# A change to a kernel

A Trainium2 kernel in raw Bass. Each change is traced through the code before it is run; then its result is given, and at the end why.

## The inputs

From the reference program:

~~~python
D_MODEL = 1024
BATCH = 1
SEQ = 512
DEPTH = 1
A_HEADS = 8
A_HEAD_DIM = 64
A_WIDTH = A_HEADS * A_HEAD_DIM
IDX_HEADS = 8
IDX_DIM = 32
TOPK_MAX = 256
DSA_BLOCK = 64
S5_WIDTH = 512
S5_GROUP = 16
S5_GROUPS = S5_WIDTH // S5_GROUP
S5_STATE = 64
DT_MIN = 0.001
DT_MAX = 0.1
GLA_HEADS = 4
GLA_DK = 64
GLA_DV = 128
GLA_QK = GLA_HEADS * GLA_DK
GLA_VW = GLA_HEADS * GLA_DV
GLA_RANK = 16
GLA_TAU = 16.0
GLA_CHUNK = 64
N_BRANCH = 3
BRANCH_WIDTH = 512
D_FF = 2816
CONV_W = 3
EPS = 1e-6
IN_SPLITS = (A_WIDTH, A_WIDTH, A_WIDTH,
             IDX_HEADS * IDX_DIM, IDX_DIM, IDX_HEADS,
             S5_WIDTH,
             GLA_QK, GLA_QK, GLA_VW, GLA_VW,
             GLA_RANK,
             N_BRANCH * D_MODEL)
D_IN = sum(IN_SPLITS)
kernel_name = 'hybrid_gated_dsa_s5_gla_trunk'
~~~

The reference program's inputs, by name, type and shape:

~~~text
x: float32 [1, 512, 1024]
c: float32 [1, 1024]
mix_mod_w: float32 [1, 1024, 3072]
mix_mod_b: float32 [1, 3072]
mix_pre_g: float32 [1, 1024]
mix_post_g: float32 [1, 1024]
w_in: float32 [1, 1024, 6968]
s5_lam_re: float32 [1, 32, 64]
s5_lam_im: float32 [1, 32, 64]
s5_log_dt: float32 [1, 32]
s5_b_re: float32 [1, 32, 64, 16]
s5_b_im: float32 [1, 32, 64, 16]
s5_c_re: float32 [1, 32, 16, 64]
s5_c_im: float32 [1, 32, 16, 64]
s5_d: float32 [1, 512]
s5_w_glu: float32 [1, 512, 1024]
gla_w_gate: float32 [1, 16, 256]
gla_b_gate: float32 [1, 256]
gla_norm_g: float32 [1, 4, 128]
w_branch: float32 [1, 3, 512, 1024]
w_out: float32 [1, 1024, 1024]
ffn_mod_w: float32 [1, 1024, 3072]
ffn_mod_b: float32 [1, 3072]
ffn_pre_g: float32 [1, 1024]
ffn_post_g: float32 [1, 1024]
ffn_w_up: float32 [1, 1024, 5632]
ffn_conv_w: float32 [1, 3, 5632]
ffn_conv_b: float32 [1, 5632]
ffn_w_down: float32 [1, 2816, 1024]
~~~

## The kernel

This version passes the check below. Parts that the changes do not touch are left out, as marked.

~~~python
from contextlib import ExitStack
import math
import concourse.bass as bass
from concourse import mybir
F32 = mybir.dt.float32
F32R = mybir.dt.float32r
U32 = mybir.dt.uint32
ALU = mybir.AluOpType
ACT = mybir.ActivationFunctionType
AX = mybir.AxisListType
P = 128
T = 512
D = 1024
NT = T // P
NK = D // P
HA, DH = 8, 64
HI, DI = 8, 32
TOPK = min(256, T // 4)
BW = 512
NB = BW // P
NBR = 3
SG, SP_, SN = 32, 16, 64
GP = SG // 2
L = P // SP_
NM = T // L
GH, GDK, GDV, GC = 4, 64, 128, 64
NC = T // GC
RANK = 16
TAU = 16.0
FF = 2816
NF = FF // P
EPS = 1e-6
BIG = 1.0e30
TAKEN = -3.4e38
NEVER = -3.3e38
C_AQ, C_AK, C_AV, C_IQ, C_IK, C_IW = 0, 512, 1024, 1536, 1792, 1824
C_U, C_GQ, C_GK, C_GV, C_GR, C_LR, C_GL = 1832, 2344, 2600, 2856, 3368, 3880, 3896
V_MB, V_PRE, V_POST, V_C, V_SD, V_GB, V_GN, V_FMB, V_FPRE, V_FPOST = 0, 24, 32, 40, 48, 52, 54, 58, 82, 90
V_CW, V_CB, V_LR, V_LI, V_N = 98, 230, 274, 290, 306
RING = 3
SW = 256
def count_up(parts):
    at, n = {}, 0
    for name, uses in parts:
        at[name] = n
        n += uses
    return at
SLAB = count_up([("mod", 8), ("iq", 1), ("u", 2), ("q", 2), ("k", 2), ("v", 2), ("modg", 4), ("gq", 1), ("gk", 1),
                 ("gv", 2), ("gr", 2), ("glu", 2), ("merge", 24), ("out", 4), ("up", 22), ("down", 11), ("end", 0)])
PARTS = ((0, 0), (0, 1), (1, 0))
ACC = count_up([("x", NK), ("iq", 2), ("ik", 1), ("lr", 1), ("iw", 1), ("u", 4), ("q", 4), ("k", 4), ("v", 4),
                ("gq", 2), ("gk", 2), ("gv", 4), ("gr", 4), ("glu", 8), ("merge", 48), ("out", 8), ("up", 44),
                ("down", 4), ("xo", 8)])
SIDE = count_up([("vec", 1), ("ctr", 2), ("mod", 1), ("dots", 24), ("w1", 8), ("lag", 2), ("shift", 8), ("state", 4),
                 ("modg", 1), ("y", 4), ("z", 2), ("att", 64), ("ya", 4), ("kt", 2), ("kv", 4), ("gatt", 4),
                 ("o", 4), ("ot", 4), ("fmod", 12), ("down", 3)])
SLOW = count_up([("rms0", 1), ("pv", 4), ("rms1", 1), ("rms2", 1), ("down", 1), ("rms3", 1)])
def s_use(i):
    return SIDE["att"] + max(2 * i - 1, 0)
def pt_use(i):
    return SIDE["att"] + min(2 * i + 2, 2 * NT * HA - 1)
DOWN_ORDER = (7, 0, 1, 2, 3, 4, 5, 6)
class Steps:
    def __init__(self, eng, sem):
        self.eng, self.sem, self.n = eng, sem, 0
    def do(self, ins):
        ins.then_inc(self.sem, 1)
        self.n += 1
    def settle(self):
        self.eng.wait_ge(self.sem, self.n)
def trunk_kernel(nc, x, c, mix_mod_w, mix_mod_b, mix_pre_g, mix_post_g, w_in, s5_lam_re, s5_lam_im, s5_log_dt,
# ... lines 72 to 75 left out
    with ctx:
        def sb(name, shape, dt=F32):
            return ctx.enter_context(nc.sbuf_tensor(name, shape, dt))
        def sem(name):
            return ctx.enter_context(nc.semaphore(name))
        def sems(name, n):
            return [sem(f"{name}{i}") for i in range(n)]
        with ExitStack() as early:
            def region(stack, name, shape, dt=F32):
                return stack.enter_context(nc.sbuf_tensor(name, shape, dt))
# ... lines 86 to 102 left out
        fmod_slab = sb("fmod_slab", [P, NK, SW])
# ... lines 104 to 115 left out
        vT = sb("vT", [P, V_N])
        ident = sb("ident", [P, P])
        wide = sb("wide", [P, (L - 1) * SP_ + P])
        mean = sb("mean", [P, P])
        chunkmask = sb("chunkmask", [P, P])
        csil = sb("csil", [P, NK])
        mod = sb("mod", [P, 24])
        fmod = sb("fmod", [P, 24])
        pre = sb("pre", [P, NK])
        post = sb("post", [P, NK])
# ... lines 126 to 136 left out
        sc = sb("sc", [P, 28, GP])
        gemv = sb("gemv", [P, 2, SW])
        bank = [ctx.enter_context(nc.psum_tensor(f"bank{i}", [P, 512], F32)) for i in range(8)]
        x_keep = nc.dram_tensor("x_keep", (P, NK, T), F32).ap()
        u_dram = nc.dram_tensor("u_dram", (SG, SP_, L, NM), F32).ap()
        y_dram = nc.dram_tensor("y_dram", (SG, SP_, L, NM), F32).ap()
        def tiles(region, n):
            return region.rearrange("p (a t) -> p a t", a=n)
# ... lines 145 to 147 left out
        xtok = a_w1t[:, 0:4096].rearrange("p (a d) -> p a d", a=NT)
        xT = tiles(a_w1, NK)
        sq = tiles(a_wk[:, 0:1024], 2)
        rb = a_wk[:, 1024:1536]
# ... lines 152 to 158 left out
        w1 = a_w1.rearrange("p (c g n) -> p c g n", c=2, g=GP)
# ... lines 160 to 168 left out
        lag = a_s5[:, 2048:2560]
        crow = a_q[:, 0:1024].rearrange("p (c r d n) -> p c r d n", c=2, r=4, d=2)
        gq, gk, cum, e1 = (tiles(a_w1[:, 1024 * i:1024 * i + 1024], 2) for i in range(4))
# ... lines 172 to 176 left out
        gatt = a_tmp.rearrange("p (h t q) -> p h t q", h=GH, t=NT)
# ... lines 178 to 187 left out
        slab_in = sems("slab_in", RING)
        slab_used = sem("slab_used")
# ... lines 190 to 196 left out
        fmod_in = sem("fmod_in")
        gemv_k = sem("gemv_k")
        acc_done = sem("acc_done")
        acc_out = sems("acc_out", 4)
        side_done = sem("side_done")
        side_out = sems("side_out", 3)
# ... lines 203 to 205 left out
        x_in, vec_in, c_in, b_in, dt_in, small_in = (sem(n) for n in (
            "x_in", "vec_in", "c_in", "b_in", "dt_in", "small_in"))
        x_kept, x_back, u_store, ub_in, y_store, y_in, out_st = (sem(n) for n in (
            "x_kept", "x_back", "u_store", "ub_in", "y_store", "y_in", "out_st"))
        consts = sem("consts")
# ... lines 211 to 213 left out
        c_sig, c_silu = sem("c_sig"), sem("c_silu")
        mod_ready, post_ready = sem("mod_ready"), sem("post_ready")
        hx, h_ready = sem("hx"), sem("h_ready")
# ... lines 217 to 234 left out
        def acc(n):
            return bank[n % 4]
        def side(n):
            return bank[4 + n % 3]
        slow = bank[7]
        def acc_read(eng, n):
            eng.wait_ge(acc_done, n + 1)
        def acc_copied(eng, n):
            eng.wait_ge(acc_out[n % 4], n // 4 + 1)
        def side_read(eng, n):
            eng.wait_ge(side_done, n + 1)
        def side_copied(eng, n):
            eng.wait_ge(side_out[n % 3], n // 3 + 1)
        def slow_read(eng, n):
            eng.wait_ge(slow_done, n + 1)
        def slow_copied(eng, n):
            eng.wait_ge(slow_out, n + 1)
        def down_bank(m):
            if m < 4:
                return acc(ACC["down"] + m)
            return side(SIDE["down"] + m - 4) if m < 7 else slow
        def slab_k(s, cols=SW):
            return ring[:, s % RING, :].rearrange("p (k n) -> p k n", n=cols)
        def rows(w):
            return w.rearrange("(k p) n -> p k n", p=P)
        def split_no(s):
            return s - SLAB["merge"]
        block = ctx.enter_context(nc.Block())
        def o_part(b):
            return og[:, 2 * (b // 2):2 * (b // 2) + 2, :].rearrange("p t (h d e) -> p t d h e", h=2, d=2)[:, :, b % 2]
        @block.sync
        def _(sp):
            def load(s, view, src):
                if s >= RING:
                    sp.wait_ge(slab_used, s - RING + 1)
                sp.dma_start(view, src).then_inc(slab_in[s % RING], 16)
            def slabs(name, w, col, n):
                for j in range(n):
                    load(SLAB[name] + j, slab_k(SLAB[name] + j), rows(w[:, col + SW * j:col + SW * j + SW]))
            def half_slabs(name, w, col):
                for j in range(2):
                    load(SLAB[name] + j, slab_k(SLAB[name] + j, BW), rows(w[BW * j:BW * j + BW, col:col + BW]))
            win = w_in[0]
            slabs("mod", mix_mod_w[0], 0, 8)
            slabs("iq", win, C_IQ, 1)
            slabs("u", win, C_U, 2)
            slabs("q", win, C_AQ, 2)
            slabs("k", win, C_AK, 2)
            half_slabs("v", win, C_AV)
            slabs("modg", mix_mod_w[0], 2 * D, 4)
            slabs("gq", win, C_GQ, 1)
            slabs("gk", win, C_GK, 1)
            half_slabs("gv", win, C_GV)
            slabs("gr", win, C_GR, 2)
            for j in range(2):
                load(SLAB["glu"] + j, slab_k(SLAB["glu"] + j, BW), rows(s5_w_glu[0][:, BW * j:BW * j + BW]))
            for n in range(SIDE["o"], SIDE["o"] + 4):
                side_read(sp, n)
            with sp.Fori(1, 3) as it:
                for step in range(6):
                    jj, i = step // NBR, step % NBR
                    for m, (w, kt, col) in enumerate(((win, NK, C_GL + D * i), (w_branch[0, i], NB, 0))):
                        s = SLAB["merge"] + 2 * step + m
                        sp.wait_ge(slab_used, it * 12 + (s - RING + 1 - 12))
                        sp.dma_start(slab_k(s)[:, 0:kt, :], rows(w[:, bass.ds(it * (2 * SW) + (col + SW * (jj - 2)), SW)])
                                     ).then_inc(slab_in[s % RING], 16)
                    sp.wait_ge(gemv_k, it * (6 * NK) + NK * (step - 6 + 1))
                    sp.dma_start(fmod_slab[:, :, :], rows(ffn_mod_w[0][:, bass.ds(it * (6 * SW) + SW * (step - 6), SW)])
                                 ).then_inc(fmod_in, 16)
            slabs("out", w_out[0], 0, 4)
            up = ffn_w_up[0]
            with sp.Fori(0, 3) as it:
                for m in range(6):
                    s, half, pair = SLAB["up"] + m, m % 2, m // 2
                    at = sp.snap(it * (3 * SW) + (FF * half + SW * pair))
                    free = sp.snap(it * 6 + (s - RING + 1))
                    sp.wait_ge(slab_used, free)
                    sp.dma_start(slab_k(s), rows(up[:, bass.ds(at, SW)])).then_inc(slab_in[s % RING], 16)
            for m in range(18, 22):
                s, col = SLAB["up"] + m, FF * (m % 2) + SW * (m // 2)
                load(s, slab_k(s), rows(up[:, col:col + SW]))
            for j in range(NF // 2):
                s = SLAB["down"] + j
                load(s, slab_k(s, D), rows(ffn_w_down[0][2 * P * j:2 * P * j + 2 * P, :]))
            for tt in range(NT):
                for half in range(2):
                    acc_copied(sp, ACC["xo"] + 2 * tt + half)
                sp.dma_start(out[0, P * tt:P * tt + P, :], xo[:, tt, :]).then_inc(out_st, 16)
            sp.wait_ge(out_st, 16 * NT)
        @block.gpsimd
        def _(pool):
            st = Steps(pool, gstep)
            small = rows(w_in[0])
            for half in range(2):
                for cc, w in enumerate((s5_c_re, s5_c_im)):
                    pool.dma_start(crow[:, cc, :, half, :],
                                   w[0].rearrange("(r g) p n -> (g p) r n", r=4)).then_inc(c_in, 16)
            for cc, w in enumerate((s5_b_re, s5_b_im)):
                pool.dma_start(brow[:, cc, :, :], w[0].rearrange("(g d) n p -> (d n) g p", d=2)).then_inc(b_in, 16)
            for at, col, n in ((4 * DI, C_IW, HI), (4 * DI + HI, C_LR, RANK), *((DI * r, C_IK, DI) for r in range(4))):
                pool.dma_start(wsmall[:, :, at:at + n], small[:, :, col:col + n]).then_inc(small_in, 16)
            pool.dma_start(wgate[:, :], gla_w_gate[0]).then_inc(small_in, 16)
            st.do(pool.memset(ident[:, :], 0.0))
            st.do(pool.memset(wide[:, :], 0.0))
            st.do(pool.memset(chunkmask[:, :], 1.0))
            pool.memset(mean[:, :], 1.0 / D).then_inc(consts, 1)
            st.settle()
            for m, width in ((ident, P), (wide, (L - 1) * SP_ + P)):
# ... lines 343 to 348 left out
            for k in range(NK - 4, NK):
                acc_copied(pool, ACC["x"] + k)
            pool.dma_start(x_keep, xT).then_inc(x_kept, 16)
            pool.wait_ge(s5_pow, 1)
            side_copied(pool, SIDE["ctr"])
# ... lines 354 to 411 left out
            cols = vT[:, V_CW:V_CW + 8 * NF].rearrange("p (j h n) -> p j h n", j=4, h=2)
# ... lines 413 to 424 left out
        def _(act):
            st = Steps(act, astep)
            def copy(dst, src, signal, scale=1.0):
                act.activation(dst, src, ACT.Copy, scale=scale).then_inc(signal, 1)
            def acc_copy(n, dst, src=None, scale=1.0):
                acc_read(act, n)
                copy(dst, acc(n)[:, :] if src is None else src, acc_out[n % 4], scale)
            def side_copy(n, dst, src=None, scale=1.0):
                side_read(act, n)
                copy(dst, side(n)[:, :] if src is None else src, side_out[n % 3], scale)
            def squares(k, src, norm, signal):
                if k >= 2:
                    act.wait_ge(sq_used, (NK - 1) * norm + k - 1)
                act.activation(sq[:, k % 2], src, ACT.Square).then_inc(signal, 1)
            def root(name):
                slow_copied(act, SLOW[name])
                act.activation(rb, rb, ACT.Sqrt).then_inc(rms_root, 1)
            act.dma_start(xtok, x[0].rearrange("(a p) d -> p a d", p=P)).then_inc(x_in, 16)
            at = 0
            for v, n in ((mix_mod_b, 24), (mix_pre_g, 8), (mix_post_g, 8), (c, 8), (s5_d, 4), (gla_b_gate, 2),
                         (gla_norm_g, 4), (ffn_mod_b, 24), (ffn_pre_g, 8), (ffn_post_g, 8)):
                src = v[0] if n != 4 or v.shape[-1] != GDV else v[0].rearrange("a b -> (a b)")
                act.dma_start(vrow[at:at + n, 0, :], src.rearrange("(a b) -> a b", b=P)).then_inc(vec_in, 16)
                at += n
            taps_rows = ffn_conv_w[0].rearrange("j (n b) -> (j n) b", b=P)
# ... lines 450 to 455 left out
            log_dt = sc[:, 24:26, :].rearrange("p a g -> p (a g)")
            act.dma_start(log_dt, s5_log_dt[0].partition_broadcast(P)).then_inc(dt_in, 16)
            act.wait_ge(dt_in, 16)
# ... lines 459 to 462 left out
            side_copy(SIDE["vec"], vT[:, :], side(SIDE["vec"])[:, 0:V_N])
            side_copied(act, SIDE["vec"])
            act.activation(csil[:, :], vT[:, V_C:V_C + NK], ACT.Sigmoid).then_inc(c_sig, 1)
# ... lines 466 to 477 left out
            for k in range(NK):
                n = ACC["x"] + k
                acc_read(act, n)
                st.do(act.activation(xT[:, k], acc(n)[:, :], ACT.Copy))
                squares(k, acc(n)[:, :], 0, acc_out[n % 4])
            act.wait_ge(s5_ang, 1)
            act.activation(sc[:, 4, :], sc[:, 2, :], ACT.Exp).then_inc(s5_trig, 1)
            act.wait_ge(s5_ang, 2)
            act.activation(sc[:, 6, :], sc[:, 7, :], ACT.Sin).then_inc(s5_trig, 1)
            act.activation(sc[:, 5, :], sc[:, 3, :], ACT.Sin).then_inc(s5_trig, 1)
            root("rms0")
            act.wait_ge(mod_ready, 1)
            for k in range(NK):
                act.wait_ge(hx, k + 1)
                act.activation(hT[:, k], hT[:, k], ACT.Identity, scale=pre[:, k:k + 1],
                               bias=mod[:, k:k + 1]).then_inc(h_ready, 1)
# ... lines 494 to 586 left out
            def top(s, per=0, it=0, kt=NK):
                act.wait_ge(slab_in[s % RING], it * (16 * per // RING) + 16 * (s // RING + 1))
                if split_no(s) >= 2:
                    act.wait_ge(slab_used, it * per + (s - 1))
                act.activation(w_hi[:, split_no(s) % 2, 0:kt * SW], ring[:, s % RING, 0:kt * SW], ACT.Copy
                               ).then_inc(w_top, 1)
# ... lines 593 to 647 left out
            def ff_top_part(j):
                act.wait_ge(ff_ready, 2 + 2 * j + 2)
                act.activation(ff_hi[:, j % 2], arena[:, 2 * T * j:2 * T * j + 2 * T], ACT.Copy).then_inc(ff_top, 1)
# ... lines 651 to 678 left out
        def _(dve):
            st = Steps(dve, vstep)
            tt_, ts, stt = dve.tensor_tensor, dve.tensor_scalar, dve.scalar_tensor_tensor
            def cmul(out_r, out_i, ar, ai, br, bi, t):
                st.do(tt_(t[0], ar, br, ALU.mult))
                st.do(tt_(t[1], ai, bi, ALU.mult))
                st.do(tt_(t[2], ar, bi, ALU.mult))
                st.do(tt_(t[3], ai, br, ALU.mult))
                st.settle()
                st.do(tt_(out_r, t[0], t[1], ALU.subtract))
                st.do(tt_(out_i, t[2], t[3], ALU.add))
            def inverse_rms(norm, n):
                slow_read(dve, n)
                ts(rb, slow[:, :], EPS, None, ALU.add).then_inc(slow_out, 1)
                dve.wait_ge(rms_root, norm + 1)
                dve.reciprocal(rb, rb).then_inc(rinv, 1)
                dve.wait_ge(rinv, norm + 1)
            S = [sc[:, i, :] for i in range(28)]
            side_copied(dve, SIDE["vec"])
            dve.wait_ge(c_sig, 1)
            tt_(csil[:, :], csil[:, :], vT[:, V_C:V_C + NK], ALU.mult).then_inc(c_silu, 1)
            lr, li = vT[:, V_LR:V_LR + GP], vT[:, V_LI:V_LI + GP]
            dve.wait_ge(dt_exp, 2)
# ... lines 702 to 706 left out
            ROUND = 1.5 * 2.0 ** 23
# ... lines 708 to 760 left out
            inverse_rms(0, SLOW["rms0"])
            for k in range(NK):
                tt_(hT[:, k], xT[:, k], rb, ALU.mult).then_inc(hx, 1)
            dve.wait_ge(x_in, 16)
            acc_copied(dve, ACC["x"] + NK - 1)
            for i in range(L):
# ... lines 767 to 770 left out
            side_read(dve, SIDE["mod"])
            tt_(mod[:, 0:16], side(SIDE["mod"])[:, 0:16], vT[:, V_MB:V_MB + 16], ALU.add
                ).then_inc(side_out[SIDE["mod"] % 3], 1)
            side_copied(dve, SIDE["mod"])
            stt(pre[:, :], mod[:, 8:16], 1.0, vT[:, V_PRE:V_PRE + NK], ALU.add, ALU.mult).then_inc(mod_ready, 1)
# ... lines 776 to 856 left out
            side_read(dve, SIDE["modg"])
            tt_(mod[:, 16:24], side(SIDE["modg"])[:, 0:8], vT[:, V_MB + 16:V_MB + 24], ALU.add
                ).then_inc(side_out[SIDE["modg"] % 3], 1)
            side_copied(dve, SIDE["modg"])
            tt_(post[:, :], mod[:, 16:24], vT[:, V_POST:V_POST + NK], ALU.mult).then_inc(post_ready, 1)
            for a in range(GH):
                n = ACC["gr"] + a
                dve.wait_ge(r_sig, a + 1)
                tt_(sr[:, a], sr[:, a], acc(n)[:, :], ALU.mult).then_inc(acc_out[n % 4], 1)
            for a in range(2):
                n = SIDE["z"] + a
# ... lines 868 to 947 left out
            for b in range(4):
                for i in range(2):
                    v, col = o_part(b)[:, i], 16 + 4 * b + 2 * i
                    tt_(v, v, stat[:, col:col + 2].unsqueeze(2).broadcast_to([P, 2, GDV]), ALU.mult).then_inc(o_norm, 1)
            def rest(s, per=0, it=0, kt=NK):
                dve.wait_ge(w_top, it * per + (split_no(s) + 1))
                tt_(w_lo[:, s % RING, 0:kt * SW], ring[:, s % RING, 0:kt * SW],
                    w_hi[:, split_no(s) % 2, 0:kt * SW].bitcast(F32), ALU.subtract).then_inc(w_ready, 1)
            dve.sem_inc(gemv_k, NK)
            slow_read(dve, SLOW["pv"] + NT - 1)
# ... lines 958 to 970 left out
            def modulate(part, slab, count, it=0, per=0):
                for k in range(NK):
                    if k == 0:
                        ts(part, slab[:, 0, :], csil[:, 0:1], None, ALU.mult).then_inc(gemv_k, 1)
                    else:
                        dve.wait_ge(gemv_k, it * per + (count + k))
                        stt(part, slab[:, k, :], csil[:, k:k + 1], part, ALU.mult, ALU.add).then_inc(gemv_k, 1)
            with dve.Fori(0, 2) as it:
                for step in range(6):
                    jj, i = step // NBR, step % NBR
                    dve.wait_ge(fmod_in, it * 96 + 16 * (step + 1))
                    n = SIDE["fmod"] + step
                    dve.wait_ge(side_out[(n - 2) % 3], it * 2 + ((n - 2) // 3 + 1))
                    modulate(gemv[:, step % 2], fmod_slab, NK * (step + 1), it, 6 * NK)
                    for q in range(2):
                        n = ACC["merge"] + 4 * step + q
                        m = merged[:, bass.ds(it * 4 + (2 * jj + q), 1), :].squeeze(1)
                        dve.wait_ge(acc_done, it * 24 + (n + 3))
                        dve.wait_ge(acc_out[n % 4], it * 6 + (n // 4 + 1))
                        dst = m if i == 0 else mtmp
# ... lines 991 to 1010 left out
            for s in range(SLAB["out"] + 2, SLAB["out"] + 4):
                rest(s)
            for step in range(9, 12):
                side_copied(dve, SIDE["fmod"] + step)
            st.do(tt_(fpost[:, :], fmod[:, 16:24], vT[:, V_FPOST:V_FPOST + NK], ALU.mult))
            stt(fpre[:, :], fmod[:, 8:16], 1.0, vT[:, V_FPRE:V_FPRE + NK], ALU.add, ALU.mult).then_inc(fmod_ready, 1)
            def residual(factor, signal):
                for k in range(NK):
                    st.do(tt_(yT[:, k], yT[:, k], rb, ALU.mult))
                for k in range(NK):
                    dve.wait_ge(vstep, st.n - NK + k + 1)
                    stt(x1[:, k], yT[:, k], factor[:, k:k + 1], x1[:, k], ALU.mult, ALU.add).then_inc(signal, 1)
            inverse_rms(1, SLOW["rms1"])
            dve.wait_ge(x_back, 16)
# ... lines 1025 to 1053 left out
            def ff_rest(j):
                dve.wait_ge(ff_top, j + 1)
                tt_(ff_lo[:, j % 2], arena[:, 2 * T * j:2 * T * j + 2 * T], ff_hi[:, j % 2].bitcast(F32), ALU.subtract
                    ).then_inc(ff_split, 1)
# ... lines 1058 to 1073 left out
        def _(pe):
            def mm(dst, w, moving, start, stop, signal=None, **kw):
                ins = pe.matmul(dst, w, moving, start=start, stop=stop, **kw)
                if signal is not None:
                    ins.then_inc(signal, 1)
            def take(s):
                pe.wait_ge(slab_in[s % RING], 16 * (s // RING + 1))
            def acc_free(n):
                if n >= 4:
                    acc_copied(pe, n - 4)
            def side_free(n):
                if n >= 3:
                    side_copied(pe, n - 3)
            def channel_tile(n, s, q, moving, kt=NK, cols=SW):
                acc_free(n)
                for k in range(kt):
                    mm(acc(n)[:, :], slab_k(s, cols)[:, k, P * q:P * q + P], moving[:, k], k == 0, k == kt - 1,
                       slab_used if k == 0 and q == 0 else acc_done if k == kt - 1 else None)
            def split_tile(n, s, q, moving, kt=NK, used=True, dst=None):
                for k in range(kt):
                    for i, (wp, mp) in enumerate(PARTS):
                        w = (w_hi[:, split_no(s) % 2], w_lo[:, s % RING])[wp].rearrange("p (k n) -> p k n", n=SW)
                        first, last = k == i == 0, k == kt - 1 and i == 2
                        mm(acc(n)[:, :], w[:, k, P * q:P * q + P], moving[mp][:, k], first, last,
                           acc_done if last else slab_used if first and q == 0 else None)
            def project(name, a):
                s = SLAB[name] + a // 2
                if a % 2 == 0:
                    take(s)
                channel_tile(ACC[name] + a, s, a % 2, hT)
            def token_tiles(name):
                for half in range(2):
                    s = SLAB[name] + half
                    take(s)
                    for tt in range(NT):
                        n = ACC[name] + tt
                        if half == 0:
                            acc_free(n)
                        for k in range(4):
                            mm(acc(n)[:, :], hT[:, 4 * half + k, P * tt:P * tt + P], slab_k(s, BW)[:, k, :],
                               half == k == 0, half == 1 and k == 3,
                               slab_used if tt == k == 0 else acc_done if half == 1 and k == 3 else None)
            def modulate(name, slabs, use):
                side_free(use)
                for j in range(slabs):
                    take(SLAB[name] + j)
                    for q in range(2):
                        for k in range(NK):
                            last = j == slabs - 1 and q == 1 and k == NK - 1
                            mm(side(use)[:, 2 * j + q:2 * j + q + 1], slab_k(SLAB[name] + j)[:, k, P * q:P * q + P],
                               csil[:, k:k + 1], k == 0, k == NK - 1,
                               side_done if last else slab_used if q == k == 0 and SLAB[name] + j else None)
            def sum_squares(k, name):
                mm(slow[:, :], mean[:, :], sq[:, k % 2], k == 0, k == NK - 1,
                   slow_done if k == NK - 1 else sq_used)
            def dots(d):
                n, tt, h = SIDE["dots"] + d, 1 + d // HI, d % HI
                part, w = slice(DI * (h % 4), DI * (h % 4) + DI), P * (tt + 1)
                side_free(n)
                mm(side(n)[:, 0:w], iqT[part, h // 4, P * tt:P * tt + P], ikT[part, 0:w], True, True, side_done)
# ... lines 1134 to 1138 left out
            pe.transpose(side(n)[:, V_CW + P:V_N], vrow[0:V_N - V_CW - P, 2, :],
                         ident[0:V_N - V_CW - P, 0:V_N - V_CW - P]).then_inc(side_done, 1)
            pe.wait_ge(c_in, 64)
            for cc in range(2):
                n = SIDE["ctr"] + cc
                for r in range(4):
                    ins = pe.transpose(side(n)[:, P * r:P * r + P],
                                       crow[:, cc, r].rearrange("p d n -> p (d n)"), ident[:, :])
                ins.then_inc(side_done, 1)
            pe.wait_ge(x_in, 16)
            for k in range(NK + 1):
                if k < NK:
                    n = ACC["x"] + k
                    acc_free(n)
                    for tt in range(NT):
                        ins = pe.transpose(acc(n)[:, P * tt:P * tt + P], xtok[:, tt, P * k:P * k + P], ident[:, :])
                    ins.then_inc(acc_done, 1)
                if k:
                    acc_copied(pe, ACC["x"] + k - 1)
                    sum_squares(k - 1, "rms0")
            pe.wait_ge(c_silu, 1)
            modulate("mod", 8, SIDE["mod"])
            pe.wait_ge(h_ready, NK)
            project("iq", 0)
            project("iq", 1)
            pe.wait_ge(small_in, 16 * 7)
            for name, c0, w in (("ik", 0, P), ("lr", 4 * DI + HI, RANK)):
                n = ACC[name]
# ... lines 1167 to 1216 left out
            modulate("modg", 4, SIDE["modg"])
# ... lines 1218 to 1339 left out
            with pe.Fori(0, 2) as it:
                for step in range(6):
                    i, s = step % NBR, SLAB["merge"] + 2 * step
                    for m, moving, kt in ((0, (h_hi, h_lo), NK), (1, (ys_hi[i], ys_lo[:, i]), NB)):
                        pe.wait_ge(w_ready, it * 12 + (split_no(s) + m + 1))
                        for q in range(2):
                            n = ACC["merge"] + 4 * step + 2 * m + q
                            pe.wait_ge(acc_out[n % 4], it * 6 + n // 4)
                            split_tile(n, s + m, q, moving, kt)
                    n = SIDE["fmod"] + step
                    pe.wait_ge(gemv_k, it * (6 * NK) + NK * (step + 2))
                    pe.wait_ge(side_out[n % 3], it * 2 + n // 3)
                    for q in range(2):
                        mm(side(n)[:, q:q + 1], gemv[:, step % 2, P * q:P * q + P], mean[:, 0:1], True, True,
                           side_done if q else None)
# ... lines 1355 to 1367 left out
            for k in range(NK):
# ... lines 1369 to 1373 left out
            def up_pair(it, pair):
                for r in range(4):
                    n, s = ACC["up"] + 4 * pair + r, SLAB["up"] + 2 * pair + r // 2
                    if r % 2 == 0:
                        pe.wait_ge(w_ready, it * 6 + (split_no(s) + 1))
                    pe.wait_ge(acc_out[n % 4], it * 3 + n // 4)
                    split_tile(n, s, r % 2, (h_hi, h_lo))
# ... lines 1381 to 1420 left out
_INS = ['x', 'c', 'mix_mod_w', 'mix_mod_b', 'mix_pre_g', 'mix_post_g', 'w_in', 's5_lam_re', 's5_lam_im', 's5_log_dt', 's5_b_re', 's5_b_im', 's5_c_re', 's5_c_im', 's5_d', 's5_w_glu', 'gla_w_gate', 'gla_b_gate', 'gla_norm_g', 'w_branch', 'w_out', 'ffn_mod_w', 'ffn_mod_b', 'ffn_pre_g', 'ffn_post_g', 'ffn_w_up', 'ffn_conv_w', 'ffn_conv_b', 'ffn_w_down']
_OUTS = [((1, T, D), 'float32')]
def kernel(**inputs):
# ... lines 1424 to 1429 left out
    for name in _INS:
        a = _np.ascontiguousarray(inputs[name])
        arrays[f"in_{name}_dram"] = a
        args.append(nc.dram_tensor(f"in_{name}_dram", a.shape, _mybir.dt.from_np(a.dtype), kind="ExternalInput").ap())
    for i, (shape, dtype) in enumerate(_OUTS):
        dt = _mybir.dt.from_np(_np.dtype(dtype))
        args.append(nc.dram_tensor(f"out_{i}_dram", shape, dt, kind="ExternalOutput").ap())
# ... lines 1437 to 1440 left out
~~~

## The check

Each version is built for the chip and then run in the instruction-level simulator with its race detector on. The run must end, and the outputs must be finite and agree with the reference within bounds. A version can fail by a data race, a semaphore race, a deadlock, NaN or inf, wrong values, a read of memory that it has not written, or a refusal by the build. The simulator fills memory that was never written with NaN and refuses most reads of bytes that still belong to an earlier tile.

## Change 1, to the kernel above

~~~diff
--- before.py
+++ after.py
@@ -45,15 +45,15 @@
         at[name] = n
         n += uses
     return at
-SLAB = count_up([("mod", 8), ("iq", 1), ("u", 2), ("q", 2), ("k", 2), ("v", 2), ("modg", 4), ("gq", 1), ("gk", 1),
+SLAB = count_up([("mod", 8), ("iq", 1), ("u", 2), ("q", 2), ("k", 2), ("v", 2), ("gq", 1), ("gk", 1),
                  ("gv", 2), ("gr", 2), ("glu", 2), ("merge", 24), ("out", 4), ("up", 22), ("down", 11), ("end", 0)])
 PARTS = ((0, 0), (0, 1), (1, 0))
 ACC = count_up([("x", NK), ("iq", 2), ("ik", 1), ("lr", 1), ("iw", 1), ("u", 4), ("q", 4), ("k", 4), ("v", 4),
                 ("gq", 2), ("gk", 2), ("gv", 4), ("gr", 4), ("glu", 8), ("merge", 48), ("out", 8), ("up", 44),
                 ("down", 4), ("xo", 8)])
-SIDE = count_up([("vec", 1), ("ctr", 2), ("mod", 1), ("dots", 24), ("w1", 8), ("lag", 2), ("shift", 8), ("state", 4),
-                 ("modg", 1), ("y", 4), ("z", 2), ("att", 64), ("ya", 4), ("kt", 2), ("kv", 4), ("gatt", 4),
-                 ("o", 4), ("ot", 4), ("fmod", 12), ("down", 3)])
+SIDE = count_up([("vec", 1), ("mod", 1), ("ctr", 2), ("dots", 24), ("w1", 8), ("lag", 2), ("shift", 8), ("state", 4),
+                 ("y", 4), ("z", 2), ("att", 64), ("ya", 4), ("kt", 2), ("kv", 4), ("gatt", 4),
+                 ("o", 4), ("ot", 4), ("fmod", 12), ("modg", 1), ("down", 3)])
 SLOW = count_up([("rms0", 1), ("pv", 4), ("rms1", 1), ("rms2", 1), ("down", 1), ("rms3", 1)])
 def s_use(i):
     return SIDE["att"] + max(2 * i - 1, 0)
@@ -194,8 +194,9 @@
         m_split = sem("m_split")
         h2_top, h2_ready = sem("h2_top"), sem("h2_ready")
         ff_top, ff_split = sem("ff_top"), sem("ff_split")
-        fmod_in = sem("fmod_in")
-        gemv_k = sem("gemv_k")
+        fmod_in, modg_in = sem("fmod_in"), sem("modg_in")
+        fmod_used = sem("fmod_used")
+        mod_k, gemv_k = sem("mod_k"), sem("gemv_k")
         acc_done = sem("acc_done")
         acc_out = sems("acc_out", 4)
         side_done = sem("side_done")
@@ -212,7 +213,7 @@
         rms_root, rinv = sem("rms_root"), sem("rinv")
         sq_ready = sem("sq_ready")
         c_sig, c_silu = sem("c_sig"), sem("c_silu")
-        mod_ready, post_ready = sem("mod_ready"), sem("post_ready")
+        mod_ready = sem("mod_ready")
         hx, h_ready = sem("hx"), sem("h_ready")
         dt_exp, s5_ang, s5_trig, s5_pow = sem("dt_exp"), sem("s5_ang"), sem("s5_trig"), sem("s5_pow")
         s5_tables, w2_ready = sem("s5_tables"), sem("w2_ready")
@@ -281,7 +282,6 @@
             slabs("q", win, C_AQ, 2)
             slabs("k", win, C_AK, 2)
             half_slabs("v", win, C_AV)
-            slabs("modg", mix_mod_w[0], 2 * D, 4)
             slabs("gq", win, C_GQ, 1)
             slabs("gk", win, C_GK, 1)
             half_slabs("gv", win, C_GV)
@@ -290,6 +290,7 @@
                 load(SLAB["glu"] + j, slab_k(SLAB["glu"] + j, BW), rows(s5_w_glu[0][:, BW * j:BW * j + BW]))
             for n in range(SIDE["o"], SIDE["o"] + 4):
                 side_read(sp, n)
+            sp.sem_inc(fmod_used, 1)
             with sp.Fori(1, 3) as it:
                 for step in range(6):
                     jj, i = step // NBR, step % NBR
@@ -298,7 +299,7 @@
                         sp.wait_ge(slab_used, it * 12 + (s - RING + 1 - 12))
                         sp.dma_start(slab_k(s)[:, 0:kt, :], rows(w[:, bass.ds(it * (2 * SW) + (col + SW * (jj - 2)), SW)])
                                      ).then_inc(slab_in[s % RING], 16)
-                    sp.wait_ge(gemv_k, it * (6 * NK) + NK * (step - 6 + 1))
+                    sp.wait_ge(fmod_used, it * 6 + (step - 5))
                     sp.dma_start(fmod_slab[:, :, :], rows(ffn_mod_w[0][:, bass.ds(it * (6 * SW) + SW * (step - 6), SW)])
                                  ).then_inc(fmod_in, 16)
             slabs("out", w_out[0], 0, 4)
@@ -324,6 +325,18 @@
         @block.gpsimd
         def _(pool):
             st = Steps(pool, gstep)
+            st.do(pool.memset(ident[:, :], 0.0))
+            st.do(pool.memset(wide[:, :], 0.0))
+            st.do(pool.memset(chunkmask[:, :], 1.0))
+            pool.memset(mean[:, :], 1.0 / D).then_inc(consts, 1)
+            st.settle()
+            for m, width in ((ident, P), (wide, (L - 1) * SP_ + P)):
+                pool.affine_select(out=m[:, :], in_=m[:, :], compare_op=ALU.not_equal, fill=1.0, base=0,
+                                   pattern=[[-1, width]], channel_multiplier=1).then_inc(consts, 1)
+            st.do(pool.affine_select(out=chunkmask[:, :], in_=chunkmask[:, :], compare_op=ALU.is_ge, fill=0.0,
+                                     base=0, pattern=[[1, P]], channel_multiplier=-1))
+            st.settle()
+            pool.memset(chunkmask[0:GC, GC:P], 0.0).then_inc(consts, 1)
             small = rows(w_in[0])
             for half in range(2):
                 for cc, w in enumerate((s5_c_re, s5_c_im)):
@@ -334,18 +347,6 @@
             for at, col, n in ((4 * DI, C_IW, HI), (4 * DI + HI, C_LR, RANK), *((DI * r, C_IK, DI) for r in range(4))):
                 pool.dma_start(wsmall[:, :, at:at + n], small[:, :, col:col + n]).then_inc(small_in, 16)
             pool.dma_start(wgate[:, :], gla_w_gate[0]).then_inc(small_in, 16)
-            st.do(pool.memset(ident[:, :], 0.0))
-            st.do(pool.memset(wide[:, :], 0.0))
-            st.do(pool.memset(chunkmask[:, :], 1.0))
-            pool.memset(mean[:, :], 1.0 / D).then_inc(consts, 1)
-            st.settle()
-            for m, width in ((ident, P), (wide, (L - 1) * SP_ + P)):
-                pool.affine_select(out=m[:, :], in_=m[:, :], compare_op=ALU.not_equal, fill=1.0, base=0,
-                                   pattern=[[-1, width]], channel_multiplier=1).then_inc(consts, 1)
-            st.do(pool.affine_select(out=chunkmask[:, :], in_=chunkmask[:, :], compare_op=ALU.is_ge, fill=0.0,
-                                     base=0, pattern=[[1, P]], channel_multiplier=-1))
-            st.settle()
-            pool.memset(chunkmask[0:GC, GC:P], 0.0).then_inc(consts, 1)
             for k in range(NK - 4, NK):
                 acc_copied(pool, ACC["x"] + k)
             pool.dma_start(x_keep, xT).then_inc(x_kept, 16)
@@ -409,6 +410,10 @@
                                    hi[:, :, :].bitcast(F32), ALU.subtract).then_inc(h_split, 1)
             side_copied(pool, SIDE["ot"])
             pool.dma_start(x1, x_keep).then_inc(x_back, 16)
+            for j in range(4):
+                pool.wait_ge(fmod_used, 12 + j + 1)
+                pool.dma_start(fmod_slab[:, :, :], rows(mix_mod_w[0][:, 2 * D + SW * j:2 * D + SW * j + SW])
+                               ).then_inc(modg_in, 16)
             cols = vT[:, V_CW:V_CW + 8 * NF].rearrange("p (j h n) -> p j h n", j=4, h=2)
             dst = [cs[:, s].rearrange("p j (h n) -> p j h n", h=2) for s in range(3)]
             for s in range(3):
@@ -439,7 +444,6 @@
             def root(name):
                 slow_copied(act, SLOW[name])
                 act.activation(rb, rb, ACT.Sqrt).then_inc(rms_root, 1)
-            act.dma_start(xtok, x[0].rearrange("(a p) d -> p a d", p=P)).then_inc(x_in, 16)
             at = 0
             for v, n in ((mix_mod_b, 24), (mix_pre_g, 8), (mix_post_g, 8), (c, 8), (s5_d, 4), (gla_b_gate, 2),
                          (gla_norm_g, 4), (ffn_mod_b, 24), (ffn_pre_g, 8), (ffn_post_g, 8)):
@@ -453,16 +457,28 @@
             for i, v in enumerate((s5_lam_re, s5_lam_im)):
                 act.dma_start(vrow[48 + 16 * i:64 + 16 * i, 2, :],
                               v[0].rearrange("(g d) n -> g (d n)", d=2)).then_inc(vec_in, 16)
+            act.dma_start(xtok, x[0].rearrange("(a p) d -> p a d", p=P)).then_inc(x_in, 16)
             log_dt = sc[:, 24:26, :].rearrange("p a g -> p (a g)")
             act.dma_start(log_dt, s5_log_dt[0].partition_broadcast(P)).then_inc(dt_in, 16)
+            side_copy(SIDE["vec"], vT[:, :], side(SIDE["vec"])[:, 0:V_N])
+            side_copied(act, SIDE["vec"])
+            act.activation(csil[:, :], vT[:, V_C:V_C + NK], ACT.Sigmoid).then_inc(c_sig, 1)
             act.wait_ge(dt_in, 16)
             for d in range(2):
                 part = slice(SN * d, SN * d + SN)
                 act.activation(sc[part, 1, :], log_dt[part].rearrange("p (g d) -> p d g", d=2)[:, d, :], ACT.Exp
                                ).then_inc(dt_exp, 1)
-            side_copy(SIDE["vec"], vT[:, :], side(SIDE["vec"])[:, 0:V_N])
-            side_copied(act, SIDE["vec"])
-            act.activation(csil[:, :], vT[:, V_C:V_C + NK], ACT.Sigmoid).then_inc(c_sig, 1)
+            for k in range(NK):
+                n = ACC["x"] + k
+                acc_read(act, n)
+                st.do(act.activation(xT[:, k], acc(n)[:, :], ACT.Copy))
+                squares(k, acc(n)[:, :], 0, acc_out[n % 4])
+            root("rms0")
+            act.wait_ge(mod_ready, 1)
+            for k in range(NK):
+                act.wait_ge(hx, k + 1)
+                act.activation(hT[:, k], hT[:, k], ACT.Identity, scale=pre[:, k:k + 1],
+                               bias=mod[:, k:k + 1]).then_inc(h_ready, 1)
             for cc in range(2):
                 n = SIDE["ctr"] + cc
                 side_read(act, n)
@@ -475,22 +491,11 @@
                         copy(cT[part, cc], src, side_out[n % 3])
                     else:
                         st.do(act.activation(cT[part, cc], src, ACT.Copy))
-            for k in range(NK):
-                n = ACC["x"] + k
-                acc_read(act, n)
-                st.do(act.activation(xT[:, k], acc(n)[:, :], ACT.Copy))
-                squares(k, acc(n)[:, :], 0, acc_out[n % 4])
             act.wait_ge(s5_ang, 1)
             act.activation(sc[:, 4, :], sc[:, 2, :], ACT.Exp).then_inc(s5_trig, 1)
             act.wait_ge(s5_ang, 2)
             act.activation(sc[:, 6, :], sc[:, 7, :], ACT.Sin).then_inc(s5_trig, 1)
             act.activation(sc[:, 5, :], sc[:, 3, :], ACT.Sin).then_inc(s5_trig, 1)
-            root("rms0")
-            act.wait_ge(mod_ready, 1)
-            for k in range(NK):
-                act.wait_ge(hx, k + 1)
-                act.activation(hT[:, k], hT[:, k], ACT.Identity, scale=pre[:, k:k + 1],
-                               bias=mod[:, k:k + 1]).then_inc(h_ready, 1)
             for a in range(2):
                 acc_copy(ACC["iq"] + a, iqT[:, a])
             acc_copy(ACC["ik"], ikT)
@@ -693,10 +698,32 @@
                 dve.wait_ge(rms_root, norm + 1)
                 dve.reciprocal(rb, rb).then_inc(rinv, 1)
                 dve.wait_ge(rinv, norm + 1)
-            S = [sc[:, i, :] for i in range(28)]
+            def modulate(part, slab, count, signal, it=0, per=0):
+                for k in range(NK):
+                    if k == 0:
+                        ts(part, slab[:, 0, :], csil[:, 0:1], None, ALU.mult).then_inc(signal, 1)
+                    else:
+                        dve.wait_ge(signal, it * per + (count + k))
+                        stt(part, slab[:, k, :], csil[:, k:k + 1], part, ALU.mult, ALU.add).then_inc(signal, 1)
             side_copied(dve, SIDE["vec"])
             dve.wait_ge(c_sig, 1)
             tt_(csil[:, :], csil[:, :], vT[:, V_C:V_C + NK], ALU.mult).then_inc(c_silu, 1)
+            dve.wait_ge(c_silu, 1)
+            for j in range(8):
+                s = SLAB["mod"] + j
+                dve.wait_ge(slab_in[s % RING], 16 * (s // RING + 1))
+                if j >= 2:
+                    dve.wait_ge(slab_used, s - 1)
+                modulate(gemv[:, j % 2], slab_k(s), NK * j, mod_k)
+            inverse_rms(0, SLOW["rms0"])
+            for k in range(NK):
+                tt_(hT[:, k], xT[:, k], rb, ALU.mult).then_inc(hx, 1)
+            side_read(dve, SIDE["mod"])
+            stt(mod[:, 0:16], side(SIDE["mod"])[:, 0:16], float(D), vT[:, V_MB:V_MB + 16], ALU.mult, ALU.add
+                ).then_inc(side_out[SIDE["mod"] % 3], 1)
+            side_copied(dve, SIDE["mod"])
+            stt(pre[:, :], mod[:, 8:16], 1.0, vT[:, V_PRE:V_PRE + NK], ALU.add, ALU.mult).then_inc(mod_ready, 1)
+            S = [sc[:, i, :] for i in range(28)]
             lr, li = vT[:, V_LR:V_LR + GP], vT[:, V_LI:V_LI + GP]
             dve.wait_ge(dt_exp, 2)
             tt_(S[2], lr, S[1], ALU.mult).then_inc(s5_ang, 1)
@@ -758,9 +785,6 @@
             t = [a_tmp[:, 256 * i:256 * i + 256].rearrange("p (g q) -> p g q", g=GP) for i in range(4)]
             cmul(bb[:, 0], bb[:, 1], *f, brow[:, 0], brow[:, 1], t)
             st.settle()
-            inverse_rms(0, SLOW["rms0"])
-            for k in range(NK):
-                tt_(hT[:, k], xT[:, k], rb, ALU.mult).then_inc(hx, 1)
             dve.wait_ge(x_in, 16)
             acc_copied(dve, ACC["x"] + NK - 1)
             for i in range(L):
@@ -768,11 +792,6 @@
                     "p (g q) -> p g q", g=GP) for n in range(4)]
                 a = [p[:, :, L - 1 - i:L - i].broadcast_to([P, GP, SP_]) for p in (apr, api)]
                 cmul(w1T[:, 0, :, i, :], w1T[:, 1, :, i, :], *a, bb[:, 0], bb[:, 1], t)
-            side_read(dve, SIDE["mod"])
-            tt_(mod[:, 0:16], side(SIDE["mod"])[:, 0:16], vT[:, V_MB:V_MB + 16], ALU.add
-                ).then_inc(side_out[SIDE["mod"] % 3], 1)
-            side_copied(dve, SIDE["mod"])
-            stt(pre[:, :], mod[:, 8:16], 1.0, vT[:, V_PRE:V_PRE + NK], ALU.add, ALU.mult).then_inc(mod_ready, 1)
             mag, pc, ps = S[17], S[18], S[19]
             st.do(tt_(mag, S[4], S[4], ALU.mult))
             src = (S[6], S[5])
@@ -854,11 +873,6 @@
                 cmul(xst[:, 0, g, 1:], xst[:, 1, g, 1:], zst[:, 0, g], zst[:, 1, g], ph[:, 0, g], ph[:, 1, g], t)
                 st.settle()
             dve.memset(xst[:, :, :, 0:1], 0.0).then_inc(state_ready, 1)
-            side_read(dve, SIDE["modg"])
-            tt_(mod[:, 16:24], side(SIDE["modg"])[:, 0:8], vT[:, V_MB + 16:V_MB + 24], ALU.add
-                ).then_inc(side_out[SIDE["modg"] % 3], 1)
-            side_copied(dve, SIDE["modg"])
-            tt_(post[:, :], mod[:, 16:24], vT[:, V_POST:V_POST + NK], ALU.mult).then_inc(post_ready, 1)
             for a in range(GH):
                 n = ACC["gr"] + a
                 dve.wait_ge(r_sig, a + 1)
@@ -953,7 +967,6 @@
                 dve.wait_ge(w_top, it * per + (split_no(s) + 1))
                 tt_(w_lo[:, s % RING, 0:kt * SW], ring[:, s % RING, 0:kt * SW],
                     w_hi[:, split_no(s) % 2, 0:kt * SW].bitcast(F32), ALU.subtract).then_inc(w_ready, 1)
-            dve.sem_inc(gemv_k, NK)
             slow_read(dve, SLOW["pv"] + NT - 1)
             for h in range(GH):
                 n = SIDE["ot"] + h
@@ -968,20 +981,13 @@
             for h in range(GH):
                 dve.wait_ge(y2_top, h + 1)
                 tt_(ys_lo[:, 2, h], ys[:, 2, h], ys_hi2[:, h].bitcast(F32), ALU.subtract).then_inc(y2_ready, 1)
-            def modulate(part, slab, count, it=0, per=0):
-                for k in range(NK):
-                    if k == 0:
-                        ts(part, slab[:, 0, :], csil[:, 0:1], None, ALU.mult).then_inc(gemv_k, 1)
-                    else:
-                        dve.wait_ge(gemv_k, it * per + (count + k))
-                        stt(part, slab[:, k, :], csil[:, k:k + 1], part, ALU.mult, ALU.add).then_inc(gemv_k, 1)
             with dve.Fori(0, 2) as it:
                 for step in range(6):
                     jj, i = step // NBR, step % NBR
                     dve.wait_ge(fmod_in, it * 96 + 16 * (step + 1))
                     n = SIDE["fmod"] + step
                     dve.wait_ge(side_out[(n - 2) % 3], it * 2 + ((n - 2) // 3 + 1))
-                    modulate(gemv[:, step % 2], fmod_slab, NK * (step + 1), it, 6 * NK)
+                    modulate(gemv[:, step % 2], fmod_slab, NK * step, gemv_k, it, 6 * NK)
                     for q in range(2):
                         n = ACC["merge"] + 4 * step + q
                         m = merged[:, bass.ds(it * 4 + (2 * jj + q), 1), :].squeeze(1)
@@ -1008,8 +1014,16 @@
             s = SLAB["out"] + 1
             tt_(w_lo[:, s % RING, NB * SW:], ring[:, s % RING, NB * SW:], w_hi[:, 1, NB * SW:].bitcast(F32), ALU.subtract
                 ).then_inc(half_ready, 1)
-            for s in range(SLAB["out"] + 2, SLAB["out"] + 4):
-                rest(s)
+            rest(SLAB["out"] + 2)
+            for j in range(4):
+                dve.wait_ge(modg_in, 16 * (j + 1))
+                if j < 2:
+                    side_copied(dve, SIDE["fmod"] + 10 + j)
+                else:
+                    dve.wait_ge(fmod_used, 12 + j)
+                modulate(gemv[:, j % 2], fmod_slab, NK * (12 + j), gemv_k)
+                if j == 1:
+                    rest(SLAB["out"] + 3)
             for step in range(9, 12):
                 side_copied(dve, SIDE["fmod"] + step)
             st.do(tt_(fpost[:, :], fmod[:, 16:24], vT[:, V_FPOST:V_FPOST + NK], ALU.mult))
@@ -1020,6 +1034,11 @@
                 for k in range(NK):
                     dve.wait_ge(vstep, st.n - NK + k + 1)
                     stt(x1[:, k], yT[:, k], factor[:, k:k + 1], x1[:, k], ALU.mult, ALU.add).then_inc(signal, 1)
+            side_read(dve, SIDE["modg"])
+            st.do(stt(mod[:, 16:24], side(SIDE["modg"])[:, 0:8], float(D), vT[:, V_MB + 16:V_MB + 24], ALU.mult, ALU.add))
+            st.settle()
+            tt_(post[:, :], mod[:, 16:24], vT[:, V_POST:V_POST + NK], ALU.mult).then_inc(side_out[SIDE["modg"] % 3], 1)
+            side_copied(dve, SIDE["modg"])
             inverse_rms(1, SLOW["rms1"])
             dve.wait_ge(x_back, 16)
             residual(post, x1_ready)
@@ -1088,7 +1107,7 @@
                 acc_free(n)
                 for k in range(kt):
                     mm(acc(n)[:, :], slab_k(s, cols)[:, k, P * q:P * q + P], moving[:, k], k == 0, k == kt - 1,
-                       slab_used if k == 0 and q == 0 else acc_done if k == kt - 1 else None)
+                       slab_used if k == 0 and q == 0 and s != SLAB["iq"] else acc_done if k == kt - 1 else None)
             def split_tile(n, s, q, moving, kt=NK, used=True, dst=None):
                 for k in range(kt):
                     for i, (wp, mp) in enumerate(PARTS):
@@ -1113,16 +1132,10 @@
                             mm(acc(n)[:, :], hT[:, 4 * half + k, P * tt:P * tt + P], slab_k(s, BW)[:, k, :],
                                half == k == 0, half == 1 and k == 3,
                                slab_used if tt == k == 0 else acc_done if half == 1 and k == 3 else None)
-            def modulate(name, slabs, use):
-                side_free(use)
-                for j in range(slabs):
-                    take(SLAB[name] + j)
-                    for q in range(2):
-                        for k in range(NK):
-                            last = j == slabs - 1 and q == 1 and k == NK - 1
-                            mm(side(use)[:, 2 * j + q:2 * j + q + 1], slab_k(SLAB[name] + j)[:, k, P * q:P * q + P],
-                               csil[:, k:k + 1], k == 0, k == NK - 1,
-                               side_done if last else slab_used if q == k == 0 and SLAB[name] + j else None)
+            def modulate(use, j, part, signal, last):
+                for q in range(2):
+                    mm(side(use)[:, 2 * j + q:2 * j + q + 1], part[:, P * q:P * q + P], mean[:, 0:1], True, True,
+                       side_done if last and q else signal if last or q else None)
             def sum_squares(k, name):
                 mm(slow[:, :], mean[:, :], sq[:, k % 2], k == 0, k == NK - 1,
                    slow_done if k == NK - 1 else sq_used)
@@ -1138,13 +1151,7 @@
             pe.transpose(side(n)[:, V_CW:V_CW + P], vrow[:, 1, :], ident[:, :])
             pe.transpose(side(n)[:, V_CW + P:V_N], vrow[0:V_N - V_CW - P, 2, :],
                          ident[0:V_N - V_CW - P, 0:V_N - V_CW - P]).then_inc(side_done, 1)
-            pe.wait_ge(c_in, 64)
-            for cc in range(2):
-                n = SIDE["ctr"] + cc
-                for r in range(4):
-                    ins = pe.transpose(side(n)[:, P * r:P * r + P],
-                                       crow[:, cc, r].rearrange("p d n -> p (d n)"), ident[:, :])
-                ins.then_inc(side_done, 1)
+            side_free(SIDE["mod"])
             pe.wait_ge(x_in, 16)
             for k in range(NK + 1):
                 if k < NK:
@@ -1156,8 +1163,17 @@
                 if k:
                     acc_copied(pe, ACC["x"] + k - 1)
                     sum_squares(k - 1, "rms0")
-            pe.wait_ge(c_silu, 1)
-            modulate("mod", 8, SIDE["mod"])
+                j = k - 1
+                if j >= 0:
+                    pe.wait_ge(mod_k, NK * (j + 1))
+                    modulate(SIDE["mod"], j, gemv[:, j % 2], slab_used, j == 7)
+            pe.wait_ge(c_in, 64)
+            for cc in range(2):
+                n = SIDE["ctr"] + cc
+                for r in range(4):
+                    ins = pe.transpose(side(n)[:, P * r:P * r + P],
+                                       crow[:, cc, r].rearrange("p d n -> p (d n)"), ident[:, :])
+                ins.then_inc(side_done, 1)
             pe.wait_ge(h_ready, NK)
             project("iq", 0)
             project("iq", 1)
@@ -1214,7 +1230,6 @@
                         col = NM * (g // 2 % 8)
                         mm(side(n)[part, col:col + NM], w1[:, cc, g // 2, part], ub[:, g], True, True,
                            side_done if g == 16 * hf + 15 else None)
-            modulate("modg", 4, SIDE["modg"])
             project("gq", 0)
             project("gq", 1)
             project("gk", 0)
@@ -1347,11 +1362,11 @@
                             pe.wait_ge(acc_out[n % 4], it * 6 + n // 4)
                             split_tile(n, s + m, q, moving, kt)
                     n = SIDE["fmod"] + step
-                    pe.wait_ge(gemv_k, it * (6 * NK) + NK * (step + 2))
+                    pe.wait_ge(gemv_k, it * (6 * NK) + NK * (step + 1))
                     pe.wait_ge(side_out[n % 3], it * 2 + n // 3)
                     for q in range(2):
                         mm(side(n)[:, q:q + 1], gemv[:, step % 2, P * q:P * q + P], mean[:, 0:1], True, True,
-                           side_done if q else None)
+                           side_done if q else fmod_used)
             pe.wait_ge(m_split, 2 * NK)
             for k in range(NK + 1):
                 if k < NK:
@@ -1365,6 +1380,12 @@
                 if k:
                     acc_copied(pe, ACC["out"] + k - 1)
                     sum_squares(k - 1, "rms1")
+                if k in (3, 5, 7, 8):
+                    j = (3, 5, 7, 8).index(k)
+                    if j == 0:
+                        side_free(SIDE["modg"])
+                    pe.wait_ge(gemv_k, NK * (12 + j + 1))
+                    modulate(SIDE["modg"], j, gemv[:, j % 2], fmod_used, j == 3)
             for k in range(NK):
                 pe.wait_ge(sq_ready, k + 1)
                 if k == 0:
~~~

### Trace

1. Hunks in order.
- SLAB loses `modg`; SIDE becomes vec 0, mod 1, ctr 2-3, dots 4.., state 46-49, y 50, ..., ot 138-141, fmod 142-153, modg 154, down 155-157.
- Semaphores: `modg_in`, `fmod_used`, `mod_k` added, `post_ready` removed.
- SP: four modg slabs dropped, `sp.sem_inc(fmod_used, 1)` added, fmod loads gated on `fmod_used`.
- Pool: constants built before its DMAs; four modg DMAs into `fmod_slab`.
- ACT: x DMA later, vec copy earlier, x copies and h before ctr and the S5 trig.
- DVE: `modulate` takes a signal; the mod products, rms0 and hT come before S5; modg moves into the out phase.
- PE: mod and modg become `gemv` times `mean`; ctr moves behind x; iq gives no `slab_used`.

2. Slab numbers: mod 0-7, iq 8, u 9-10, ..., glu 23-24, merge 25-48, out 49-52, up 53-74, down 75-85. Formerly slab s raised `slab_used` to s, in the printed loops at its first matmul, slab 0 giving none. Now mod j raises it to j+1 (at q=1, or q=0 for j=7), eight in all; iq gives none; u slab 9 gives 9. The convention is met again from 8 onward.
 Load 3 waits for 1, after PE waited `mod_k` 8, so DVE has read slab 0. Load 10 waits for 8, after `mod_k` 64. Load 11 waits for 9, the first u matmul, behind all iq matmuls. The 12-slab and 6-slab loops remain multiples of RING.

3. The mod products on DVE: j=0 waits `slab_in[0]` at 16, j=3 waits it at 32, j=7 waits `slab_in[1]` at 48. The wait within k is `NK * j + k` on `mod_k`, matching one increment per operation. The new `dve.wait_ge(c_silu, 1)` covers DVE's own write of `csil`; the Trainium skill warns that the engine's drain alone does not make such a read safe.
 For `gemv[:, j % 2]`, j=2 waits `slab_used` at 1, given by the q=1 matmul of j=0, so both readers are finished. j=7 waits for 6, the end of j=5. The last q=1 read of j=7 carries `side_done`, awaited by DVE's `side_read`.

4. Arithmetic: `mean` holds 1/1024, so each column is the partition sum over 1024, and `float(D)` restores it. Column 2j+q takes the 128 columns at 256j+128q. Each matmul is a start/stop of its own on a distinct column. The skill's PSUM page says first_mm clears bits of the bank, not data, so earlier columns survive.

5. Could ctr overwrite vec before it is copied? ctr+1 is use 3, bank 4, the bank of vec use 0, and the loop has no `side_free`; `side_free(SIDE["mod"])` with 1 does nothing. But PE first waits `mod_k` 64, and DVE starts those products only after `side_copied(dve, SIDE["vec"])`. The order is transitive through `pe.wait_ge(mod_k, NK * (j + 1))`. Mod is bank 5, unused before; dots use 4 waits for `side_out[1]` at 1, DVE's mod read.

6. Is there a cycle at the start? PE at k transposes x, waits for copy k-1, sums squares, then waits mod j=k-1. ACT's copies need only `acc_done` and `sq_used`. DVE j needs PE's j-2. ACT's `root("rms0")` waits on DVE after its eight products; DVE waits on sum_squares(7), which PE issues at k=8 before waiting on j=7. ACT then does h, ctr, trig; PE does ctr, then waits `h_ready`. No ring of waits. DVE's S5 needs `dt_exp`, issued on ACT before x.

7. Moved reads: `xT` is read after all of ACT's copies through the rms chain. `x_in` and the last x copy are still awaited before `w1T` replaces `xtok`. The layouts of `brow`, `bb` and the S5 tables are left out, so their aliases with `rb` or `hT` cannot be checked. `gemv`, beside the early-used `sc`, now has an early use; its address is not printed either.

8. The merge loop. SP adds 1; at it=1, step 0 waits 6-5=1, step 1 waits 2; at it=2, step 5 waits 12. PE adds one per step at q=0, after `gemv_k` shows DVE finished with `fmod_slab`. The final value is 13. The `gemv_k` offset NK disappears on DVE, in `modulate(... NK * step ...)` and in PE's `step + 1` together. SP's and PE's increments are ordered, since PE's first follows the first load.
 Does the later gate on SP block merge slabs? Slab 2(step+1) already waited for the first matmul of slab 2·step, behind PE's fmod of step-1. No new cycle.

9. Could the first fmod load overtake readers of older bytes? `fmod_slab` is allocated after the `early` stack closes, and the removed `dve.sem_inc(gemv_k, NK)` also held that load behind DVE's program. What remains is `side_read` of all four o uses on SP. The regions in `early` are left out; no printed access shows an overlap with DVE work after o. This stays a residual risk, not a finding.

10. modg. Pool j=0 waits 13: DVE has finished all twelve fmod products and so with `fmod_slab`. j=1 waits 14, given by PE's q=1 of modg 0; j=2 waits 15; j=3 waits 16. DVE j=0 and j=1 wait for the copies of fmod 10 and 11, the last users of gemv 0 and 1; j=2 waits 14 and j=3 waits 15, each covering both reads of j-2. Counts start at 96, and PE waits 104, 112, 120, 128.

11. Deadlock in the out loop: at k=3 PE waits for j=0. DVE precedes it with `rest` of slab 51, whose `top` needs `slab_used` 50, given by k=2. At k=5 PE waits for j=1, whose load was freed at k=3. `rest` of 52 follows j=1 and needs `slab_used` 51 from k=4; PE wants it at k=6. j=2 is freed at k=5 and j=3 at k=7. ACT's order of copies is partly left out, but any top needed for tile k must already follow only earlier tiles, so the added waits fit. Pool's later conv-tap work is not needed before the FFN.

12. Reading modg: use 154 is bank 5; PE's `side_free` waits for use 151 (fmod 9). One `side_done` comes at j=3, q=1, giving 155. DVE settles `mod`, computes `post`, and makes `side_out[1]` 52, exactly what `side_copied` needs. `side_copied` also orders `post` before `residual`. The down uses keep numbers and banks.

13. New operands are legal: fp32 SBUF products with [P,1] scalars, one PSUM input on each stt, SBUF-only Pool DMA. `mean` was already an operand of PE's rms sums. The constants keep their mutual order on Pool.

14. No fault is shown. The riskiest new access is the reuse of `fmod_slab` and `gemv` for modg, closed by `pool.wait_ge(fmod_used, 12 + j + 1)` and `dve.wait_ge(fmod_used, 12 + j)`. The unseen aliases of steps 7 and 9 leave some chance of a data race. A pass is forecast.

Verdict before the run: it passes the check (chance of passing: 80 in 100).

### Result

The version passed the check.

## Why change 1 passed

A near version failed with a data race:

~~~text
RaceCondition: Single-core race (core 0)
WRITE(gemv) without proper synchronization with prior op READ(gemv) which is PE instruction #14, but this WRITE is only synchronized with PE instructions through #13.
Prior Instruction I-3617 :  PE Matmult out=[dt.float32@bank5_set+1:[[512, 128], [1, 1]]] in=[dt.float32@mean_set:[[128, 128], [1, 1]], dt.float32@gemv_set+128:[[512, 128], [1, 128]]] start_tensor_calc=True stop_tensor_calc=True tile_size=(128, 128) tile_position=(0, 0) 
[cut]
~~~

From that version to this one (the hunks that bear on the fault; 5 others are left out):

~~~diff
--- before.py
+++ after.py
@@ -1133,8 +1133,8 @@
                                half == k == 0, half == 1 and k == 3,
                                slab_used if tt == k == 0 else acc_done if half == 1 and k == 3 else None)
-            def modulate(use, j, part, first, last):
+            def modulate(use, j, part, signal, last):
                 for q in range(2):
                     mm(side(use)[:, 2 * j + q:2 * j + q + 1], part[:, P * q:P * q + P], mean[:, 0:1], True, True,
-                       side_done if last and q else None if q else first)
+                       side_done if last and q else signal if last or q else None)
             def sum_squares(k, name):
                 mm(slow[:, :], mean[:, :], sq[:, k % 2], k == 0, k == NK - 1,
~~~

The weakest place is the two-slot `gemv` buffer. DVE rewrites `gemv[:, j % 2]` for j=2 after `dve.wait_ge(slab_used, s - 1)`, that is at 1. PE reads the slot twice, columns 0:128 at q=0 and 128:256 at q=1. The printed version raises the signal on the second read: `side_done if last and q else signal if last or q else None`. So 1 means that both reads of j=0 are over.

The near version had `side_done if last and q else None if q else first`: the count rose on q=0 and nothing stood on q=1, save `side_done` at the last j. The message fits. The unprotected read takes `gemv_set+128` and writes `bank5_set+1`, which is j=0, q=1, and the write is synchronized only through #13, the matmul before #14. Likely it is the early `mod` loop: if the left-out lines hold one more vec transpose, three of those, eight x transposes, one square sum and two products end at #14. The DVE write itself is cut off. The `modg` products, also in bank 5, had their `fmod_used` count on q=0 too.

At j=7 the signal stays on q=0, harmlessly: no later `gemv` write relies on it, and q=1 gives `side_done`. The deciding rule comes from the code and the message: a count raised by PE's matmuls frees a slot only if it sits on the slot's last read or on a later matmul, not on an earlier read.

The trace in hindsight. The forecast was right. Step 3 decided it: "j=2 waits `slab_used` at 1, given by the q=1 matmul of j=0, so both readers are finished", the very line in which the near version differs. Step 10 closes the same reuse for modg, "each covering both reads of j-2". Step 11 rested on ACT's order, partly left out ("must already follow only earlier tiles"); the pass settles that no deadlock occurred there. Steps 7 and 9 left buffer aliases open; the pass shows no race from them in the simulator, and settles nothing about the chip.

To carry over. When a buffer slot is read by several matmuls and a semaphore count frees it for rewriting, check that the increment stands on the last of those reads, or on a later matmul or copy that is ordered behind it, in every trip that a later writer relies on.
